# A change to a kernel

A Trainium2 kernel in Tile. Each change is traced through the code before it is run; then its result is given, and at the end why.

## The inputs

From the reference program:

~~~python
D_MODEL = 2048
BATCH = 1
SEQ = 256
DEPTH = 2
POOL_WINDOWS = (2, 4, 8, 16)
N_POOL_GROUPS = len(POOL_WINDOWS)
POOL_GROUP_DIM = D_MODEL // N_POOL_GROUPS
HEAD_DIM = 128
N_HEADS = D_MODEL // HEAD_DIM
DILATED_BRANCHES = ((128, 1), (512, 4), (2048, 16))
ATTN_BLOCK = 128
D_FF = 128 * ((8 * D_MODEL // 3 + 127) // 128)
CONV_WIDTH = 3
N_A_LAYERS = DEPTH // 2
N_B_LAYERS = DEPTH - N_A_LAYERS
DEEPNORM_ALPHA = (2.0 * DEPTH) ** 0.25
DEEPNORM_BETA = (8.0 * DEPTH) ** -0.25
LN_EPS = 1e-5
NEG_INF = -1e30
kernel_name = "yoco_pool_dilated_attn_convffn_deepnorm"
_drawn_inputs = setup_inputs
def setup_inputs(seed: int = 0) -> dict:
    key = jax.random.key(seed)
    ks = jax.random.split(key, 20)
    f32 = jnp.float32
    D, G, C, F = D_MODEL, N_POOL_GROUPS, POOL_GROUP_DIM, D_FF
    def nrm(k, shape, scale):
        return jax.random.normal(k, shape, f32) * scale
    return {
        "x": nrm(ks[0], (BATCH, SEQ, D), 1.0),
        "pool_w_in": nrm(ks[1], (N_A_LAYERS, D, D), D ** -0.5),
        "pool_w_grp": nrm(ks[2], (N_A_LAYERS, G, C, C), C ** -0.5),
        "pool_scale": 1.0 + nrm(ks[3], (N_A_LAYERS, D), 0.1),
        "pool_w_out": nrm(ks[4], (N_A_LAYERS, D, D), D ** -0.5 * DEEPNORM_BETA),
        "attn_w_q": nrm(ks[5], (N_B_LAYERS, D, D), D ** -0.5),
        "attn_w_o": nrm(ks[6], (N_B_LAYERS, D, D), D ** -0.5 * DEEPNORM_BETA),
        "shared_w_k": nrm(ks[7], (D, D), D ** -0.5),
        "shared_w_v": nrm(ks[8], (D, D), D ** -0.5 * DEEPNORM_BETA),
        "ffn_w_up": nrm(ks[9], (DEPTH, D, 2 * F), D ** -0.5 * DEEPNORM_BETA),
        "ffn_conv_w": nrm(ks[10], (DEPTH, CONV_WIDTH, 2 * F), CONV_WIDTH ** -0.5),
        "ffn_conv_b": nrm(ks[11], (DEPTH, 2 * F), 0.02),
        "ffn_w_down": nrm(ks[12], (DEPTH, F, D), F ** -0.5 * DEEPNORM_BETA),
        "ln1_g": 1.0 + nrm(ks[13], (DEPTH, D), 0.02),
        "ln1_b": nrm(ks[14], (DEPTH, D), 0.02),
        "ln2_g": 1.0 + nrm(ks[15], (DEPTH, D), 0.02),
        "ln2_b": nrm(ks[16], (DEPTH, D), 0.02),
    }
def setup_inputs(seed=0):
    import zlib
    import numpy as np
    out = dict(_drawn_inputs(seed))
    spreads = {}
    factors = {'ffn_conv_b': 8.0}
    for name, (base, spread) in spreads.items():
        noise = np.random.default_rng([zlib.crc32(name.encode()), seed]).standard_normal(out[name].shape)
        drawn = base * np.exp(spread * noise) if base else spread * noise
        out[name] = __import__('jax').numpy.asarray(drawn.astype(out[name].dtype))
    for name, factor in factors.items():
        out[name] = (out[name] * factor).astype(out[name].dtype)
    return out
~~~

## The kernel

This version passes the check below. Parts that the changes do not touch are left out, as marked.

~~~python
import math
from contextlib import ExitStack
import concourse.bass as bass
import concourse.tile as tile
from concourse import mybir
from concourse._compat import with_exitstack
from concourse.masks import make_identity
F32 = mybir.dt.float32
F32R = mybir.dt.float32r
I32 = mybir.dt.int32
AF = mybir.ActivationFunctionType
OP = mybir.AluOpType
AX = mybir.AxisListType
D = 2048
T = 256
P = 128
NQ = 4
FF = 5504
NF = FF // P
ALPHA = 4.0 ** 0.25
EPS = 1e-5
SP_AHEAD = 3
WARM = 5
WARM2 = 2
LD_AHEAD = 5
NEG = -1e30
@with_exitstack
def trunk(ctx: ExitStack, tc: tile.TileContext, x, pool_w_in, pool_w_grp, pool_scale, pool_w_out,
# ... lines 29 to 31 left out
    V, A, PE = nc.vector, nc.scalar, nc.tensor
    ctx.enter_context(tc.manual_schedule())
    const = ctx.enter_context(tc.tile_pool(name="const", bufs=1))
    rawp = ctx.enter_context(tc.tile_pool(name="rawp", bufs=3))
    wp = ctx.enter_context(tc.tile_pool(name="wp", bufs=SP_AHEAD + 1))
    xcp = ctx.enter_context(tc.tile_pool(name="xcp", bufs=7))
    hp = ctx.enter_context(tc.tile_pool(name="hp", bufs=5))
    lnp = ctx.enter_context(tc.tile_pool(name="lnp", bufs=1))
    psp = ctx.enter_context(tc.tile_pool(name="psp", bufs=8, space=bass.MemoryType.PSUM))
    def bank(nm):
        return psp.tile([P, 512], F32, name=nm, tag="ps")
    units = []
    state = {"loaded": 0, "split": 0, "done": 0}
    raw, wh, wl = {}, {}, {}
    pending, before = [], {}
    def pieces(i, nk):
        return [slice(k, k + 1) for k in range(nk)] if i < 4 else [slice(0, nk)]
    def do_load(i, part=None):
        src = units[i][0]
        if src is None:
            return
        nk, n = src.shape[0] // P, src.shape[1]
        if not part:
            raw[i] = rawp.tile([P, nk, n], F32, name=f"raw{i}", tag="raw")
        rows = src.rearrange("(k p) n -> p k n", p=P)
        ks = pieces(i, nk)
        for s in ks if part is None else ks[1:] if part else ks[:1]:
            nc.sync.dma_start(raw[i][:, s], rows[:, s])
    def do_split(i):
        if len(units[i]) > 3:
            return split_sums(i, units[i][3])
        r = raw.pop(i)
        shape = [P, r.shape[1], r.shape[2]]
        wh[i] = wp.tile(shape, F32R, name=f"wh{i}", tag="wh")
        wl[i] = wp.tile(shape, F32R, name=f"wl{i}", tag="wl")
        for j, s in enumerate(pieces(i, r.shape[1])):
            A.copy(wh[i][:, s], r[:, s])
            V.tensor_tensor(wl[i][:, s], r[:, s], wh[i][:, s].bitcast(F32), OP.subtract)
            if i == 0 and j == 0:
                x_quad(0, (1,))
    B1, B2, N1, N2 = slice(0, 2), slice(2, 4), slice(0, 256), slice(256, 512)
    def split_sums(i, kind):
        h = wh[i] = wp.tile([P, 4, 512], F32R, name=f"wh{i}", tag="wh")
        l = wl[i] = wp.tile([P, 4, 512], F32R, name=f"wl{i}", tag="wl")
# ... lines 76 to 92 left out
    def ahead(i):
        while state["loaded"] < min(len(units), i + LD_AHEAD + 1):
            do_load(state["loaded"])
            state["loaded"] += 1
        n = max(0, min(i - 1, SP_AHEAD) if i > 2 else 0)
        while state["split"] < min(len(units), i + n + 1):
            do_split(state["split"])
            state["split"] += 1
    def later(n, fn):
        if n == 0:
            fn()
        else:
            pending.append([n, fn])
    def run_units(upto):
        while state["done"] < upto:
# ... lines 108 to 118 left out
            for p in ready:
                p[1]()
            if post is not None:
                post()
            state["done"] += 1
    XW = T + 2
    def mm_quad(xq, ps, first, last, mode, mid, shifted):
        def go(h, l):
# ... lines 127 to 135 left out
            for i, (k, m) in enumerate(order):
                c = slice(m * P, (m + 1) * P)
                st, sp = first and k == 0, last and k == nk - 1
                if mode == "ab":
                    PE.matmul(ps[m], h[:, k, c], q[:, k, :, :T], start=st, stop=False)
                    PE.matmul(ps[m][:, :T], l[:, k, c], q[:, k, 0, :T], start=False, stop=sp and not shifted)
                else:
                    PE.matmul(ps[m][:, :n], h[:, k, c], q[:, k, 0, :n], start=st, stop=False)
                    PE.matmul(ps[m][:, :n], h[:, k, c], q[:, k, 1, :n], start=False, stop=False)
                    PE.matmul(ps[m][:, :n], l[:, k, c], q[:, k, 0, :n], start=False, stop=sp and not shifted)
                if sp and shifted:
                    PE.matmul(ps[m][:, :T], neg1, ST["cs"], start=False, stop=True)
                if mid is not None and i == 7:
                    mid()
        return go
    def group(w, r0s, c0, ncol, xqs, post, mode="ab", mids=(), shifted=False):
        ps = []
        for j, (r0, nr) in enumerate(r0s):
            last = j == len(r0s) - 1
            units.append((w[r0:r0 + nr, c0:c0 + ncol],
                          mm_quad(xqs[j], ps, j == 0, last, mode, mids[j] if j < len(mids) else None, shifted),
                          (lambda: post(ps)) if last else None))
    def group_tm(w, r0s, c0, ncol, xqs, post, apart=False, seven=(), early=None):
        ps, held = [], []
        def leave():
            early(*ps[2:4])
        def opened():
            ps.extend([bank("t0"), bank("t1")])
            if seven:
                ps.extend([bank("s2"), bank("s3")])
        opening, closing = (min(seven), max(seven)) if seven else (None, None)
        def mk_seven(kind, j):
            fst, fin, op, cl = j == 0, j == len(r0s) - 1, j == opening, j == closing
            def go(h, l):
                if kind == "a" and fst:
                    opened()
                x, sums = xqs[j](), seven[j]()
                def a(k, t):
                    return lambda hl, kk: x[:, k + kk, hl, t * P:t * P + P]
                def sm(i):
                    return lambda hl, kk: sums[i][hl][:, kk, :]
# ... lines 177 to 190 left out
        def go_t(h, l, q, t, j, to=None, c=slice(0, 512)):
            nk = h.shape[1]
            s = slice(t * P, t * P + P)
            to = ps[t] if to is None else to
            for k in range(nk):
                xh, xl = q[:, k, 0, s], q[:, k, 1, s]
                PE.matmul(to, xh, h[:, k, c], start=j == 0 and k == 0, stop=False)
                PE.matmul(to, xh, l[:, k, c], start=False, stop=False)
                PE.matmul(to, xl, h[:, k, c], start=False, stop=j == len(r0s) - 1 and k == nk - 1)
        def mk(j):
            def go(h, l):
# ... lines 202 to 205 left out
                held.append((h, l, xqs[j]()))
                if not apart:
                    for t in range(2):
                        go_t(*held[-1], t, j)
                    return
                go_t(*held[-1], 0, j)
                if j == len(r0s) - 1:
                    post(0, ps[0])
                    for half in range(2):
# ... lines 215 to 219 left out
        def done():
            if not apart:
                post(0, ps[0])
                if len(seven) < len(r0s):
                    post(1, ps[1])
                else:
                    post(1, ps[1], 0)
                for y, z in ST.pop("onto", ()):
                    nc.gpsimd.dma_start(y, z, accum_op=OP.add)
        for j, (r0, nr) in enumerate(r0s):
            src = w[r0:r0 + nr, c0:c0 + ncol]
            if j in seven:
                end = None if j < closing else leave if j < len(r0s) - 1 else lambda: (leave(), done())
                units.append((src, mk_seven("a", j), None, "a"))
                units.append((None, mk_seven("b", j), end, "b"))
                continue
            units.append((src, mk(j), done if j == len(r0s) - 1 else None))
    def quad_tile(nm):
        return xcp.tile([P, 4, 2, XW], F32R, name=nm, tag="xc")
    def lo_part(dst, src, n):
        V.tensor_tensor(dst[:, 0:n, 1, :T], src, dst[:, 0:n, 0, :T].bitcast(F32), OP.subtract)
    def split_act(dst, src):
        n = src.shape[1]
        A.copy(dst[:, 0:n, 0, :T], src)
        lo_part(dst, src, n)
    rows4 = [(512 * j, 512) for j in range(4)]
    pools = {}
    H, XC, XP, ST = {}, {}, {}, {}
    vec, cvec, gbx = [], [], {}
    ident = const.tile([P, P], F32, name="ident")
    onesd = const.tile([P, P], F32, name="onesd")
    neg1 = const.tile([P, P], F32R, name="neg1")
    ones4 = const.tile([P, P], F32R, name="ones4")
    epst = const.tile([P, 1], F32, name="epst")
    inv = const.tile([P, 1, 16], F32, name="inv")
    cnt = const.tile([P, 3, P], F32, name="cnt")
    negm = const.tile([P, 3, P], F32, name="negm")
    xsrcs = [lambda j=j: XC[j] for j in range(4)]
    psrcs = [lambda j=j: XP[j] for j in range(4)]
    def resid_last(c, first, lay, which, after):
        def post(ps):
            for m in range(4):
# ... lines 262 to 270 left out
            if c == 0:
                s = fold(H[0], None, "S0", F32R)
                later(1, lambda: shift(s, first, lay, which))
            elif c < 3:
                n = 3 if c == 1 and not first else 1
                later(n, lambda: stats(c))
                later(n + 1, lambda: xp(c, lay, which))
            else:
                folds(3)
                xp(3, lay, which)
                later(1, lambda: chain(ps[0], lay, which, after))
        return post
    def square(q, m):
        if m == 0:
            ST["sq"] = lnp.tile([P, 4, T], F32, name="sq", tag="sq")
        A.activation(ST["sq"][:, m:m + 2], H[q][:, m:m + 2], AF.Square)
    def fold(src, acc, nm, dt=F32):
        t2 = lnp.tile([P, 2, T], F32, name="fold2", tag="fold2")
        V.tensor_tensor(t2, src[:, 0:2, :], src[:, 2:4, :], OP.add)
        t1 = lnp.tile([P, T], dt, name=nm, tag=nm if acc is None and dt == F32 else "f1")
        V.tensor_tensor(t1, t2[:, 0, :], t2[:, 1, :], OP.add)
        if acc is None:
            return t1
        V.tensor_tensor(acc, acc, t1, OP.add)
        return acc
    def folds(q):
        ST["S"] = fold(H[q], ST["S"], "S")
        ST["Q"] = fold(ST["sq"], ST["Q"], "Q")
    def stats(q):
        square(q, 0)
        square(q, 2)
        folds(q)
    def shift(s, first, lay, which):
        ps = bank("shift")
        PE.matmul(ps[:, :T], ones4, s, start=True, stop=True)
        cs = lnp.tile([P, T], F32R, name="cs", tag="cs")
# ... lines 307 to 310 left out
        def one():
            V.tensor_tensor(H[0], H[0], cb, OP.subtract)
            if first:
                pre(1)
            stats(0)
        def two():
            xp(0, lay, which)
            if first:
                pre(2)
                pre(3)
        def pre(q):
            V.scalar_tensor_tensor(H[q], H[q], ALPHA, cb, op0=OP.mult, op1=OP.subtract)
        later(1, one)
        later(2, two)
    def xp(q, lay, which):
        g0 = 32 * which
        XP[q] = t = quad_tile("xp")
        for m in range(4):
            g = vec[lay][:, g0 + 4 * q + m:g0 + 4 * q + m + 1]
            A.activation(t[:, m, 0, :T], H[q][:, m, :], AF.Copy, scale=g)
            V.scalar_tensor_tensor(t[:, m, 1, :T], H[q][:, m, :], g, t[:, m, 0, :T].bitcast(F32),
                                   op0=OP.mult, op1=OP.subtract)
        A.copy(t[:, :, :, T:], gbx[lay, which][:, 4 * q:4 * q + 4].bitcast(F32))
    def chain(ps, lay, which, after):
        PE.matmul(ps[:, :T], onesd, ST["S"], start=True, stop=True)
        PE.matmul(ps[:, T:], onesd, ST["Q"], start=True, stop=True)
        rm = lnp.tile([P, 4, T], F32, name="rm", tag="sq")
# ... lines 338 to 341 left out
        A.activation(var, var, AF.Sqrt, bias=epst)
# ... lines 343 to 346 left out
        def norm(q):
            V.tensor_tensor(H[q], H[q], rb, OP.mult)
            V.tensor_tensor(H[q], H[q], mb, OP.subtract)
        def affine(q):
            XC[q] = quad_tile("xc")
            for m in range(4):
                j = 4 * q + m
                A.activation(H[q][:, m, :], H[q][:, m, :], AF.Identity,
                             scale=vec[lay][:, g0 + j:g0 + j + 1], bias=vec[lay][:, g0 + 16 + j:g0 + 17 + j])
            A.copy(XC[q][:, :, 0, :T], H[q])
        def lo(q):
            lo_part(XC[q], H[q], 4)
            if after is not None:
                later((8, 11, 14, 17)[q], lambda: after(q))
        norm(0)
        for q in range(4):
            if q > 0:
                later(1 + q, lambda q=q: lo(q - 1))
            later(1 + q, lambda q=q: affine(q))
            if q < 3:
                later(1 + q, lambda q=q: norm(q + 1))
        later(5, lambda: lo(3))
    def norm_evac(ps, nb, dst):
        wgb = lnp.tile([P, 4, 2], F32, name="wgb", tag="wgb", bufs=2)
        for m in range(nb):
            A.copy(wgb[:, m, :], ps[m][:, T:XW])
        for m0 in range(0, nb, 2):
            ts = [(m, dst(m)) for m in range(m0, min(nb, m0 + 2))]
            for m, t in ts:
                V.tensor_tensor(t, ps[m][:, :T], ST["rs"], OP.mult)
            for m, t in ts:
                V.scalar_tensor_tensor(t, ST["mr"], wgb[:, m, 0:1], t, op0=OP.mult, op1=OP.subtract)
                A.activation(t, t, AF.Identity, scale=-1.0, bias=wgb[:, m, 1:2])
    def turns(mark, n, nb):
        a, b = units[mark:mark + n], units[mark + n:mark + n + nb]
        units[mark:mark + n + nb] = a[:n - 1] + b[:1] + a[n - 1:] + b[1:]
    def add_last(w, rows, srcs, first, lay, which, after=None):
        for c in range(4):
            group(w, rows, 512 * c, 512, srcs, resid_last(c, first, lay, which, after),
                  mode="a" if c == 3 else "ab", shifted=c > 0 and not first)
    PADW = 16
    pooled_q, mixed_q = {}, {}
    def pool_post(g):
        def post(ps):
            pp = pools["pool"]
            w = 2 << g
            p = pools["pb"][g % 2]
            for m in range(4):
                A.copy(p[:, m, PADW:], ps[m][:, :T])
                if g < 3:
                    V.tensor_tensor(p[:, m, PADW:], p[:, m, PADW:], ps[m][:, T:], OP.add)
            cur, lo, sh = p, 0, 1
            while sh < w:
                nxt = pp.tile([P, 4, PADW + T], F32, name="sw", tag="sw", bufs=2)
                V.tensor_tensor(nxt[:, :, lo + sh:], cur[:, :, lo + sh:], cur[:, :, lo:PADW + T - sh], OP.add)
                cur, lo, sh = nxt, lo + sh, 2 * sh
            po = pp.tile([P, 4, PADW + T], F32, name="po", tag="sw", bufs=2)[:, :, :T]
            n = w - 1
            e = pp.tile([P, 4, 16], F32, name="edge", tag="edge", bufs=2)
            V.tensor_tensor(e[:, :, :n], cur[:, :, PADW:PADW + n], inv[:, :, :n].to_broadcast([P, 4, n]), OP.mult)
            V.tensor_tensor(po[:, :, :n], e[:, :, :n], p[:, :, PADW:PADW + n], OP.subtract)
            V.scalar_tensor_tensor(po[:, :, n:], cur[:, :, PADW + n:], 1.0 / w, p[:, :, PADW + n:],
                                   op0=OP.mult, op1=OP.subtract)
            def two():
                pooled_q[g] = quad_tile("pooled")
                split_act(pooled_q[g], po)
            later(1, two)
        return post
    def grp_post(g):
        def post(ps):
            mixed_q[g] = t = quad_tile("mixed")
            for m in range(4):
                sc = vec[0][:, 64 + 4 * g + m:65 + 4 * g + m]
                A.activation(t[:, m, 0, :T], ps[m][:, :T], AF.Copy, scale=sc)
                V.scalar_tensor_tensor(t[:, m, 1, :T], ps[m][:, :T], sc, t[:, m, 0, :T].bitcast(F32),
                                       op0=OP.mult, op1=OP.subtract)
        return post
    XIN = {}
    def x_quad(q, halves=(0, 1)):
        xin = XIN
        if halves[0] == 0:
            H[q] = hp.tile([P, 4, T], F32, name="h", tag="h")
            XC[q] = quad_tile("xc")
        for half in halves:
            ps = bank("xT")
            for kk in range(2):
                for t in range(2):
                    k = 2 * half + kk
                    PE.transpose(ps[:, kk * T + t * P:kk * T + t * P + P], xin[q, t][:, k * P:(k + 1) * P], ident)
            pv2 = ps.rearrange("p (k t) -> p k t", k=2)
            s = slice(2 * half, 2 * half + 2)
            A.copy(XC[q][:, s, 0, :T], pv2)
            V.tensor_tensor(XC[q][:, s, 1, :T], pv2, XC[q][:, s, 0, :T].bitcast(F32), OP.subtract)
            before.setdefault(min(q + 1, 3), []).append(lambda s=s, pv2=pv2: A.copy(H[q][:, s, :], pv2))
    def add_in(g, mids=()):
        group(pool_w_in[0], rows4, 512 * g, 512, xsrcs, pool_post(g), mode="a" if g == 3 else "ab", mids=mids)
    def add_grp(g):
        group(pool_w_grp[0, g], [(0, 512)], 0, 512, [lambda: pooled_q[g]], grp_post(g), mode="a")
    marks = []
    add_in(3, mids=[lambda q=q: x_quad(q) for q in (1, 2, 3)])
    add_in(2)
    add_grp(3)
    add_in(1)
    add_grp(2)
    add_in(0)
    add_grp(1)
    mark = len(units)
    add_last(pool_w_out[0], [(512 * j, 512) for j in (3, 2, 1, 0)], [lambda j=j: mixed_q[j] for j in (3, 2, 1, 0)],
             True, 0, 0, after=lambda q: to_tokens(q))
    outs = units[mark:]
    del units[mark:]
    units.extend(outs[:2])
    add_grp(0)
    units.extend([outs[2], outs[4], outs[3]] + outs[5:])
    marks.append(len(units))
    def ffn(lay):
        w_up, w_dn = ffn_w_up[lay], ffn_w_down[lay]
        gq, gates, xs = {}, {}, {}
        chunks = [(0, 3), (3, 6), (6, 8), (8, 11)]
        every = (0, 1, 2, 3)
        sevens = {q: every for q in range(8)}
        sevens[0] = sevens[3] = (2, 3)
        sets = {0: "C", 1: "A", 2: "B", 3: "C", 4: "A", 5: "B", 6: "A", 7: "B", 9: "A"}
        if lay == 1:
            sevens[9] = (0, 2)
        else:
            del sevens[7]
        free, done, own_at = {}, {}, {}
        def pads():
            u = pools["ffn"].tile([P, 4, 2 + T], F32, name="u", tag="t4")
            V.memset(u[:, :, 0:2], 0.0)
            return u
        def evac(ps, nb, mode):
            u = pads()
            if mode == "x":
                norm_evac(ps, nb, lambda m: u[:, m, 2:])
                return u
            for m in range(nb):
                A.copy(u[:, m, 2:], ps[m][:, T:])
                V.tensor_tensor(u[:, m, 2:], u[:, m, 2:], ps[m][:, :T], OP.add)
            return u
        def conv(u, blk0, nb, then, quick=False):
            cv = cvec[lay]
            c = pools["ffn"].tile([P, 4, T], F32, name="c", tag="t4")
            for m in range(nb):
                j = blk0 + m
                A.activation(c[:, m, :], u[:, m, 2:], AF.Identity, scale=cv[:, 2, j:j + 1], bias=cv[:, 3, j:j + 1])
            def tap(i, to):
                for m in range(nb):
                    j = blk0 + m
                    A.activation(to[:, m, :], u[:, m, i:i + T], AF.Copy, scale=cv[:, i, j:j + 1])
                V.tensor_tensor(c[:, :nb], c[:, :nb], to[:, :nb], OP.add)
            def second():
                tap(1, pools["ffn"].tile([P, 4, T], F32, name="a", tag="t4"))
            def third():
                tap(0, u[:, :, 0:T])
                then(c)
            for n, fn in ((1, second), (2, third)):
                later(0 if quick else n, fn)
        def gate_post(q, nb, mode):
            def post(ps):
                later(2 if mode == "x" else 0, lambda: gate_chain(q, nb, mode, ps))
            return post
        def gate_chain(q, nb, mode, ps):
                u = evac(ps, nb, mode)
                def gated(c):
                    def three():
                        A.activation(c[:, :nb], c[:, :nb], AF.Silu)
                        gates[q] = c
                    later(1, three)
                later(1, lambda: conv(u, 4 * q, nb, gated))
        def left_sums(q, s):
            where = sets[q]
            fp = pools["ffn"]
            pool, tag = {"A": (lnp, "sq"), "B": (hp, "h"), "C": (fp, "xsc")}[where]
            two = pool.tile([P, 2, 2, 2, P], F32R, name="xs01", tag=tag, bufs=1 if where == "C" else None)
            def apart():
                return [lnp.tile([P, 2, P], F32R, name=f"xs3{nm}", tag=nm) for nm in ("S", "Q")]
            if where == "B":
                one = apart()
            else:
                one = fp.tile([P, 2, 2, P], F32R, name="xs2", tag="xs" if where == "A" else "xsd", bufs=1)
                one = [one[:, 0], one[:, 1]]
            if q == 9:
                own = apart()
            else:
                own = [gq[q][:, 0:2, hl, P:T] for hl in range(2)]
            xs[q] = [[two[:, i, hl] for hl in range(2)] for i in range(2)] + [one, own]
            a11, a12, a21, a22 = (s[:, k:k + 2, t * P:t * P + P] for k, t in ((0, 0), (2, 0), (0, 1), (2, 1)))
            f = pools["ffn"].tile([P, 4, 2 + T], F32, name="f", tag="t4")[:, :, :T]
            d = [f[:, i].rearrange("p (k t) -> p k t", k=2) for i in range(4)]
            V.tensor_tensor(d[0], a21, a22, OP.add)
            V.tensor_tensor(d[1], d[0], a11, OP.subtract)
            V.tensor_tensor(d[2], a21, a11, OP.subtract)
            if q not in own_at:
                V.tensor_tensor(d[3], a12, d[1], OP.subtract)
            def rest():
                both = f[:, 0:2].rearrange("p s (k t) -> p s k t", k=2)
                halve([((two[:, :, 0], two[:, :, 1]), both), (one, d[2])] + [(own, d[3])] * (q not in own_at))
            def halve(vs):
                for v, src in vs:
                    A.copy(v[0], src)
                for v, src in vs:
                    V.tensor_tensor(v[1], src, v[0].bitcast(F32), OP.subtract)
            def last():
                f = pools["ffn"].tile([P, 4, 2 + T], F32, name="f", tag="t4")[:, :, :T]
                d = [f[:, i].rearrange("p (k t) -> p k t", k=2) for i in range(2)]
                for hl in range(2):
                    V.tensor_tensor(d[hl], gq[q][:, 2:4, hl, :P].bitcast(F32), two[:, 1, hl].bitcast(F32), OP.subtract)
                V.tensor_tensor(d[0], d[0], d[1], OP.add)
                halve([(own, d[0])])
            later(1, rest)
            if q in own_at:
                at(own_at[q], last)
        def val_post(q, nb, mode):
            def post(ps):
                later(1 if q == 0 else 0, lambda: val_chain(q, nb, mode, ps))
            return post
        def val_chain(q, nb, mode, ps):
            u = evac(ps, nb, mode)
            def valued(c):
                s = gates.pop(q)
                V.tensor_tensor(s[:, :nb], s[:, :nb], c[:, :nb], OP.mult)
                def three():
                    gq[q] = quad_tile("g")
                    split_act(gq[q], s[:, :nb])
                    if q in sevens:
                        left_sums(q, s)
                at(free.get(q, 0), three)
            after(done.get(q, 0) or state["done"] + (0 if q in (2, 5) or (q == 10 and lay == 0) else 1), lambda: conv(u, NF + 4 * q, nb, valued, q == 10))
        def after(u, fn):
            later(max(u - state["done"], 0), fn)
        def at(u, fn):
            later(max(u - state["done"], 1), fn)
        def up(q):
            nb = min(4, NF - 4 * q)
            x0 = q == 0
            mode = "x" if x0 else "ab"
            mark = len(units)
            group(w_up, rows4, 512 * q, nb * P, psrcs if x0 else xsrcs, gate_post(q, nb, mode),
                  mode=mode)
            group(w_up, rows4, FF + 512 * q, nb * P, xsrcs, val_post(q, nb, "ab"))
            us = units[mark:]
            del units[mark:]
            return us[:4], us[4:]
        def weave(us, ks):
            items = []
            for k in ks:
                if len(k) > 3 and k[3] == "b":
                    items[-1].append(k)
                else:
                    items.append([k])
            ends = []
            def put(item):
                units.extend(item)
                ends.append(len(units) - 1)
            for i, u in enumerate(us):
                if len(items) == 2 and i % 2 == 0:
                    put(items[i // 2])
                units.append(u)
                if len(items) > 2 and i > 0:
                    put(items[i - 1])
            return ends
        def down(n, last):
            qs = (7, 6) if n == 2 and lay == 0 else range(*chunks[n])
            rows = [(512 * q, min(512, FF - 512 * q)) for q in qs]
            srcs = [lambda q=q: gq[q] for q in qs]
            groups = []
            mark = len(units)
            for c in range(4):
                sv = {j: (lambda q=q: xs[q]) for j, q in enumerate(qs) if c in sevens.get(q, ())}
                group_tm(w_dn, rows, 512 * c, 512, srcs, tm_post(lay, n, c), apart=last and c == 3,
                         seven=sv, early=early_post(c, not last))
                groups.append(units[mark:])
                del units[mark:]
            return groups
        for q in range(3):
            for us in up(q):
                units.extend(us)
        for n in (0, 1):
            d = down(n, False)
            q = chunks[n + 1][0]
            ends = [weave(us, ks) for us, ks in zip(up(q) + up(q + 1), d)]
            free[q] = done[q + 1] = ends[3][-1]
            own_at[chunks[n][0]] = ends[1][0]
            if n == 0:
                for us in up(q + 2):
                    units.extend(us)
        d = down(2, False)
        for us, ks in zip(up(8) + up(9) + up(10), [()] + d + [()]):
            units.extend(us)
            units.extend(ks)
        free[9] = len(units) - 5
        mark = len(units)
        if lay == 0:
            rows = [(512 * q, min(512, FF - 512 * q)) for q in (8, 9, 10)]
            add_last(w_dn, rows, [lambda q=q: gq[q] for q in (8, 9, 10)], False, 0, 1)
            turns(mark, 3, 3)
        else:
            groups = down(3, True)
            for g in groups:
                units.extend(g)
            turns(mark, len(groups[0]), len(groups[1]))
    HT = {}
    def to_tokens(q):
        if q == 0:
            ST["hb"] = hp.tile([P, 4, T], F32, name="hb", tag="h")
        hb = ST["hb"]
        hf = hb.rearrange("p m t -> p (m t)")
        V.transpose(hf.rearrange("p (t m c) -> p m t c", t=2, m=4), H[q].rearrange("p m (t c) -> p m t c", t=2))
        def to():
            HT[q] = hp.tile([P, 4, T], F32, name="ht", tag="h").rearrange("p a t -> p (a t)").rearrange(
                "p (t c) -> p t c", t=2)
            return HT[q].rearrange("p t c -> p (t c)")
        moves(hf, to)
    def moves(fr, to):
        fr = fr.rearrange("p (k b j) -> p b k j", k=8, b=4)
        dst = []
        def part(i, n):
            if i == 0:
                dst.append(to().rearrange("p (k a j) -> p a k j", k=8, a=4))
            for ab in range(i, i + n):
                a, b = ab // 4, ab % 4
                nc.sync.dma_start(dst[0][32 * b:32 * b + 32, a], fr[32 * a:32 * a + 32, b])
        for k, (i, n) in enumerate(((0, 6), (6, 5), (11, 5))):
            later(k + 1, lambda i=i, n=n: part(i, n))
    def to_features(c):
        hb = hp.tile([P, 4, T], F32, name="hb", tag="h")
        hf = hb.rearrange("p m t -> p (m t)")
        V.transpose(hf.rearrange("p (m t c) -> p t m c", m=4, t=2), HT[c].rearrange("p t (m c) -> p t m c", m=4))
        def to():
            H[c] = hp.tile([P, 4, T], F32, name="h", tag="h")
            return H[c].rearrange("p m t -> p (m t)")
        moves(hf, to)
    def early_post(c, by_dma):
        def post(p16, p75):
            w = lnp.tile([P, 512], F32, name="w", tag="fold2")
            u = lnp.tile([P, 256], F32, name="u3", tag="f1")
# ... lines 685 to 689 left out
            if by_dma:
                u5 = lnp.tile([P, 256], F32, name="u5", tag="cs")
# ... lines 692 to 701 left out
    def tm_post(lay, n, c):
        parts = [slice(0, 256), slice(256, 512)]
        first, last = n == 0, n == 3
        def post(t, ps, half=None):
            y = HT[c][:, t, :]
            if lay == 0 and n == 2 and t == 1:
                later(3, lambda: to_features(c))
            if half is None and first:
# ... lines 710 to 715 left out
            else:
                V.tensor_tensor(y[:, parts[half]], y[:, parts[half]], ps[:, :256], OP.add)
            if not last:
                return
            if c == 0 and t == 0:
                ST["bn"] = lnp.tile([P, 2, 8, 6], F32, name="bn", tag="cs")
            for i in range(2) if half is None else (half,):
                V.bn_stats(ST["bn"][:, t, 2 * c + i, :], y[:, parts[i]])
            if c == 2 and t == 1:
                for nm, w in (("g", ln2_g), ("b", ln2_b)):
                    r = rawp.tile([P, 4, 512], F32, name=nm, tag="raw")
# ... lines 727 to 733 left out
        def store(by, cc, t, c=slice(0, 512)):
            by.dma_start(out[0, t * P:(t + 1) * P, 512 * cc:512 * cc + 512][:, c], HT[cc][:, t, c])
        def early():
            for t in range(2):
                for cc in range(3):
                    z = HT[cc][:, t, :]
                    V.tensor_tensor(z, z, ST["g"][:, cc, :], OP.mult)
        def finish0():
            mv = lnp.tile([P, 6], F32, name="mv", tag="mv", bufs=2)
# ... lines 743 to 749 left out
            w = lnp.tile([P, 2, 512], F32, name="w", tag="sq")
# ... lines 751 to 756 left out
            t = lnp.tile([P, 512], F32, name="w2", tag="fold2")
            V.scalar_tensor_tensor(t, g[2], mv[:, 4:5], b[2], op0=OP.mult, op1=OP.add)
            V.scalar_tensor_tensor(z[2], z[2], mv[:, 3:4], t, op0=OP.mult, op1=OP.add)
            for cc in (2, 0, 1):
                store(nc.sync, cc, 0)
        def finish1():
            mv = lnp.tile([P, 6], F32, name="mv", tag="mv", bufs=2)
            V.bn_aggr(mv[:, 0:2], ST["bn"][:, 1])
            z = [HT[cc][:, 1, :] for cc in range(4)]
            g, b = [ST["g"][:, cc, :] for cc in range(4)], [ST["b"][:, cc, :] for cc in range(4)]
            ps = [bank("gb") for cc in range(3)]
            for cc in range(3):
                PE.matmul(ps[cc], ident, b[cc], start=True, stop=False)
            A.activation(mv[:, 2:3], mv[:, 1:2], AF.Sqrt, bias=epst)
            V.reciprocal(mv[:, 3:4], mv[:, 2:3])
            V.scalar_tensor_tensor(mv[:, 4:5], mv[:, 0:1], -1.0, mv[:, 3:4], op0=OP.mult, op1=OP.mult)
            dg = lnp.tile([P, P], F32, name="dg", tag="f1")
            V.tensor_scalar(dg, ident, mv[:, 4:5], None, op0=OP.mult)
            for cc in range(3):
                PE.matmul(ps[cc], dg, g[cc], start=False, stop=True)
            V.scalar_tensor_tensor(z[3], z[3], mv[:, 0:1], g[3], op0=OP.subtract, op1=OP.mult)
            V.scalar_tensor_tensor(z[3], z[3], mv[:, 3:4], b[3], op0=OP.mult, op1=OP.add)
            store(nc.scalar, 3, 1)
            for cc in range(2):
                V.scalar_tensor_tensor(z[cc], z[cc], mv[:, 3:4], ps[cc], op0=OP.mult, op1=OP.add)
                store((nc.sync, nc.scalar)[cc], cc, 1)
            for by, c in zip((nc.sync, nc.scalar), parts):
                V.scalar_tensor_tensor(z[2][:, c], z[2][:, c], mv[:, 3:4], ps[2][:, c], op0=OP.mult, op1=OP.add)
                store(by, 2, 1, c)
        return post
    ffn(0)
    marks.append(len(units))
    scale = 1.0 / math.sqrt(P)
    qk, pr, oq, pT, vts = {}, {}, {}, {}, {}
    def v_tile(c):
        if c not in vts:
            vts[c] = pools["attn"].tile([P, 2, 512], F32, name="vt", tag="vt")
        return vts[c][:, 0, :], vts[c][:, 1, :]
    def v_post(c):
        def post(t, ps):
            v = v_tile(c)[t]
            if c > 0:
                V.tensor_tensor(v, v, ps, OP.add)
            elif t == 0:
                A.copy(v, ps)
            else:
                V.tensor_copy(v, ps)
            if t == 1 and c == 3:
                later(1, lambda: transposes(c, (0, 1)))
                later(2, lambda: transposes(c, (2, 3)))
                later(2, lambda: outputs(c, (0, 1)))
                later(3, lambda: outputs(c, (2, 3)))
        return post
    def v_early(c):
        def early(p16, p75):
            v0, v1 = v_tile(c)
            left, right = v0[:, :256], v0[:, 256:]
            A.copy(left, p16[:, :256])
            V.tensor_tensor(right, left, p16[:, 256:], OP.add)
            V.tensor_tensor(v1[:, :256], right, p75[:, :256], OP.add)
            V.tensor_tensor(right, right, p75[:, 256:], OP.add)
            V.tensor_tensor(v1[:, 256:], v1[:, :256], p75[:, 256:], OP.add)
        return early
    vsums = {}
    def v_sums(q, then):
        ap = pools["attn"]
        x = H[q]
        a11, a12, a21, a22 = (x[:, k:k + 2, t * P:t * P + P] for k, t in ((0, 0), (2, 0), (0, 1), (2, 1)))
        f = ap.tile([P, 4, T], F32, name="f", tag="k")
        d = [f[:, i].rearrange("p (k t) -> p k t", k=2) for i in range(4)]
        V.tensor_tensor(d[0], a21, a22, OP.add)
        V.tensor_tensor(d[1], d[0], a11, OP.subtract)
        V.tensor_tensor(d[2], a21, a11, OP.subtract)
        V.tensor_tensor(d[3], a12, d[1], OP.subtract)
        def rest():
            if q < 3:
                t = quad_tile("xsum")
                vsums[q] = [[t[:, i, hl, :T].rearrange("p (k t) -> p k t", k=2) for hl in range(2)] for i in range(4)]
                split_act(t, f)
                then()
                return
            w = lnp.tile([P, 2, T], F32R, name="vs0", tag="fold2")
            z = ap.tile([P, 2, T], F32R, name="vs3", tag="vs3")
            vs = [[w[:, 0], w[:, 1]], [z[:, 0], z[:, 1]]]
            for pair in (("S", "Q"), ("cs", "f1")):
                vs.append([lnp.tile([P, T], F32R, name=f"vs{nm}", tag=nm) for nm in pair])
            for i, v in enumerate(vs):
                A.copy(v[0], f[:, i])
            for i, v in enumerate(vs):
                V.tensor_tensor(v[1], f[:, i], v[0].bitcast(F32), OP.subtract)
            vsums[q] = [[u.rearrange("p (k t) -> p k t", k=2) for u in v] for v in vs]
            then()
        later(1, rest)
    def qk_post(nm, hq):
        def post(ps):
            later(2 if hq == 0 and nm == "k" else 0, lambda: evac(ps))
        def evac(ps):
            ap = pools["attn"]
            o = ap.tile([P, 4, T], F32, name=nm, tag=nm)
            qk[nm] = o
            if hq == 0 and nm == "k":
                norm_evac(ps, 4, lambda m: o[:, m, :])
            else:
                for m in range(4):
                    A.copy(o[:, m, :], ps[m][:, T:])
                    V.tensor_tensor(o[:, m, :], o[:, m, :], ps[m][:, :T], OP.add)
            if nm == "q":
                later(2, lambda: scores(hq, range(0, 2)))
                later(3, lambda: scores(hq, range(2, 4)))
                if hq < 3:
                    later(4, lambda: blocks(hq, (0, 1)))
                    later(7, lambda: blocks(hq, (2, 3)))
                    later(8, lambda: outputs(hq, (0, 1)))
                    later(11, lambda: outputs(hq, (2, 3)))
                if hq == 0:
                    later(4, lambda: v_sums(3, lambda: v_sums(1, lambda: v_sums(2, lambda: None))))
        return post
    def scores(hq, ms):
        ap = pools["attn"]
        for m in ms:
            ps = bank("s")
            q, k = qk["q"][:, m, :], qk["k"][:, m, :]
            PE.matmul(ps[:, 0:P], q[:, :P], k[:, :P], start=True, stop=True)
            PE.matmul(ps[:, P:3 * P], q[:, P:], k, start=True, stop=True)
            if m % 2 == 0:
                two = ap.tile([P, 2, 3, P], F32, name="p", tag="p", bufs=2)
            s = two[:, m % 2]
            sf, nf, cf = (t.rearrange("p a b -> p (a b)") for t in (s, negm, cnt))
            V.scalar_tensor_tensor(sf, ps[:, :3 * P], scale, nf, op0=OP.mult, op1=OP.add)
            mx = ap.tile([P, 6], F32, name="mx", tag="mx", bufs=4)
            parts = ((0, slice(0, P)), (1, slice(P, 3 * P)))
            for t, sl in parts:
                V.tensor_reduce(mx[:, t:t + 1], sf[:, sl], AX.X, OP.max)
            V.tensor_scalar(mx[:, 2:4], mx[:, 0:2], -1.0, None, op0=OP.mult)
            for t, sl in parts:
                A.activation(sf[:, sl], sf[:, sl], AF.Exp, bias=mx[:, 2 + t:3 + t])
            pr[hq, m] = (s, mx, two)
        for m in ms:
            s, mx, _ = pr[hq, m]
            sf, cf = (t.rearrange("p a b -> p (a b)") for t in (s, cnt))
            for t, sl in parts:
                V.scalar_tensor_tensor(sf[:, sl], sf[:, sl], 1.0, cf[:, sl], op0=OP.mult, op1=OP.mult,
                                       accum_out=mx[:, 4 + t:5 + t])
            V.reciprocal(mx[:, 0:2], mx[:, 4:6])
            for t, sl in parts:
                V.tensor_scalar(sf[:, sl], sf[:, sl], mx[:, t:t + 1], None, op0=OP.mult)
    def turned(hq, ms):
        pool, tag = (pools["attn"], "pT") if ms[0] == 0 else (lnp, "sq")
        t = pool.tile([P, 2, 3 * P], F32, name="pTs", tag=tag)
        for m in ms:
            pT[hq, m] = t[:, m % 2]
        return t
    def transposes(hq, ms):
        t = turned(hq, ms)
        for m in ms:
            ps = bank("pT")
            s = pr.pop((hq, m))[0]
            for i in range(3):
                PE.transpose(ps[:, i * P:(i + 1) * P], s[:, i, :], ident)
            A.copy(t[:, m % 2], ps[:, :3 * P])
    def blocks(hq, ms):
        two = pr.pop((hq, ms[0]))[2]
        pr.pop((hq, ms[1]))
        b = hp.tile([P, 6 * P], F32, name="pb", tag="h")
        V.transpose(b, two.rearrange("p h s k -> p (h s k)"))
        t = turned(hq, ms)
        to = t.rearrange("p h s -> p (h s)").rearrange("p (k a j) -> p a k j", k=6, a=4)
        fr = b.rearrange("p (k b j) -> p b k j", k=6, b=4)
        def move(rows):
            for i in rows:
                for j in range(4):
                    nc.sync.dma_start(to[32 * j:32 * j + 32, i], fr[32 * i:32 * i + 32, j])
        later(1, lambda: move((0, 1)))
        later(2, lambda: move((2, 3)))
    def outputs(hq, ms):
        if ms[0] == 0:
            oq[hq] = quad_tile("o")
        vt = vts[hq]
        for m in ms:
            hd = slice(m * P, (m + 1) * P)
            ps = bank("o")
            t = pT.pop((hq, m))
            PE.matmul(ps[:, :T], vt[:, 0, hd], t[:, :T], start=True, stop=False)
            PE.matmul(ps[:, P:T], vt[:, 1, hd], t[:, T:], start=False, stop=True)
            A.copy(oq[hq][:, m, 0, :T], ps[:, :T])
            V.tensor_tensor(oq[hq][:, m, 1, :T], ps[:, :T], oq[hq][:, m, 0, :T].bitcast(F32), OP.subtract)
    def v_group(hq):
        js = (0, 1, 2, 3)
        seven = {0: (), 1: (1, 2, 3), 2: (1, 2, 3), 3: (3,)}[hq]
        group_tm(shared_w_v, rows4, 512 * hq, 512, xsrcs, v_post(hq),
                 seven={j: (lambda j=j: vsums[j]) for j in js if j in seven}, early=v_early(hq))
    for hq in range(4):
        x0 = hq == 0
        group(shared_w_k, rows4, 512 * hq, 512, psrcs if x0 else xsrcs, qk_post("k", hq), mode="x" if x0 else "ab")
        if hq in (1, 2):
            v_group(hq)
        group(attn_w_q[0], rows4, 512 * hq, 512, xsrcs, qk_post("q", hq))
        if hq in (0, 3):
            v_group(hq)
    add_last(attn_w_o[0], rows4, [lambda j=j: oq[j] for j in range(4)], True, 1, 0, after=to_tokens)
    marks.append(len(units))
    ffn(1)
    marks.append(len(units))
    with tc.tile_pool(name="start", bufs=1) as stp:
        one1 = stp.tile([P, P], F32, name="one1")
        for q in range(NQ):
            for t in range(2):
                XIN[q, t] = stp.tile([P, 512], F32, name=f"xin{q}{t}")
            halves = [slice(0, 256), slice(256, 512)] if q == 0 else [slice(0, 512)]
            for i, h in enumerate(halves):
                for t in range(2):
                    nc.sync.dma_start(XIN[q, t][:, h], x[0, t * P:(t + 1) * P, 512 * q:512 * q + 512][:, h])
                if q == 0:
                    do_load(0, i)
            if q in (1, 2):
                do_load(q)
            if q < 3:
                state["loaded"] = q + 1
            if q == 0:
# ... lines 976 to 983 left out
        A.activation(ones4, one1, AF.Copy, scale=4.0 / D)
# ... lines 985 to 992 left out
    with tc.tile_pool(name="pool", bufs=1) as pp:
        pools["pool"] = pp
        pools["pb"] = [pp.tile([P, 4, PADW + T], F32, name=f"pb{i}") for i in range(2)]
# ... lines 996 to 998 left out
        for l in range(2):
            n = 80 if l == 0 else 64
            r = pp.tile([80, P], F32, name=f"vrow{l}")
# ... lines 1002 to 1006 left out
            cr = pp.tile([2 * NF, 4, P], F32, name=f"crow{l}")
# ... lines 1008 to 1010 left out
        def late_consts(l):
# ... lines 1012 to 1014 left out
            t = const.tile([P, 80], F32, name=f"vec{l}")
            A.copy(t[:, :n], ps[:, :n])
            vec.append(t)
            for which in ((0, 1) if l == 0 else (0,)):
                gx = const.tile([P, 16, 2, 2], F32R, name=f"gb{l}{which}")
# ... lines 1020 to 1026 left out
            t = const.tile([P, 4, 2 * NF], F32, name=f"cv{l}")
            A.copy(t, ps.rearrange("p (j c) -> p j c", j=4)[:, :, :2 * NF])
            cvec.append(t)
        def masks(i):
            both = lnp.tile([P, 4, T], F32, name="dist", tag="sq")
            dist, fm = (both[:, j, :P] for j in range(2))
            two = lnp.tile([P, 2, T], I32, name="idist", tag="fold2")
# ... lines 1034 to 1053 left out
    with tc.tile_pool(name="ffn0", bufs=4) as fp:
        pools["ffn"] = fp
        run_units(marks[1])
    with tc.tile_pool(name="attn", bufs=1) as ap:
        pools["attn"] = ap
        run_units(marks[2])
    with tc.tile_pool(name="ffn1", bufs=4) as fp:
        pools["ffn"] = fp
        run_units(marks[3])
_INS = ["x", "pool_w_in", "pool_w_grp", "pool_scale", "pool_w_out", "attn_w_q", "attn_w_o", "shared_w_k",
        "shared_w_v", "ffn_w_up", "ffn_conv_w", "ffn_conv_b", "ffn_w_down", "ln1_g", "ln1_b", "ln2_g", "ln2_b"]
_OUTS = [((1, 256, 2048), "float32")]
def kernel(**inputs):
# ... lines 1067 to 1073 left out
    for name in _INS:
        a = _np.ascontiguousarray(inputs[name])
        arrays[f"in_{name}_dram"] = a
        args.append(nc.dram_tensor(f"in_{name}_dram", a.shape, _mybir.dt.from_np(a.dtype), kind="ExternalInput").ap())
    for i, (shape, dtype) in enumerate(_OUTS):
        dt = _mybir.dt.from_np(_np.dtype(dtype))
        args.append(nc.dram_tensor(f"out_{i}_dram", shape, dt, kind="ExternalOutput").ap())
    with _tile.TileContext(nc) as tc:
        trunk(tc, *args)
    r = _run(nc, [arrays], core_ids=[0])
    got = tuple(r.results[0][f"out_{i}_dram"] for i in range(len(_OUTS)))
    return got[0]
~~~

## The check

Each version is built for the chip and then run in the instruction-level simulator with its race detector on. The run must end, and the outputs must be finite and agree with the reference within bounds. A version can fail by a data race, a semaphore race, a deadlock, NaN or inf, wrong values, a read of memory that it has not written, or a refusal by the build. The simulator fills memory that was never written with NaN and refuses most reads of bytes that still belong to an earlier tile. Tile gives a tile its slot at its first write; tiles of one tag take their slots in the order in which the code first writes them, while other ready work may be reordered; a deadlock over slots is found when the kernel is built. The race detector takes semaphore waits and drains, with what follows from them, as order. Queue order serves between TensorE's matmuls and transposes, except in the row-tile case below; on another engine it does not order a compute instruction's write after an earlier compute instruction's read, whatever the distance. It also counts as data races, when nothing orders them, two engines on one PSUM bank and 32-partition quadrant, reads included; two matmuls from different row tiles of one tiling mode into one bank and quadrant; and two Pool instructions in which different Q7 cores both read or both write the same 16 partitions, the cores being counted from each operand's start partition. A wait on an engine's compute instruction covers its earlier compute instructions. Most reads of SBUF or PSUM bytes last written under another tensor's name are refused, padding included.

## Change 1, to the kernel above

~~~diff
--- before.py
+++ after.py
@@ -466,11 +466,11 @@
         every = (0, 1, 2, 3)
         sevens = {q: every for q in range(8)}
         sevens[0] = sevens[3] = (2, 3)
-        sets = {0: "C", 1: "A", 2: "B", 3: "C", 4: "A", 5: "B", 6: "A", 7: "B", 9: "A"}
+        sets = {0: "C", 1: "A", 2: "B", 3: "C", 4: "A", 5: "B", 6: "A", 7: "CB"[lay], 9: "A"}
         if lay == 1:
             sevens[9] = (0, 2)
         else:
-            del sevens[7]
+            sevens[7] = (0, 1)
         free, done, own_at = {}, {}, {}
         def pads():
             u = pools["ffn"].tile([P, 4, 2 + T], F32, name="u", tag="t4")
@@ -527,7 +527,7 @@
             else:
                 one = fp.tile([P, 2, 2, P], F32R, name="xs2", tag="xs" if where == "A" else "xsd", bufs=1)
                 one = [one[:, 0], one[:, 1]]
-            if q == 9:
+            if len(sevens[q]) < 4 and q not in own_at:
                 own = apart()
             else:
                 own = [gq[q][:, 0:2, hl, P:T] for hl in range(2)]
@@ -866,8 +866,8 @@
                 if hq < 3:
                     later(4, lambda: blocks(hq, (0, 1)))
                     later(7, lambda: blocks(hq, (2, 3)))
-                    later(8, lambda: outputs(hq, (0, 1)))
-                    later(11, lambda: outputs(hq, (2, 3)))
+                    later(11 if hq == 1 else 8, lambda: outputs(hq, (0, 1)))
+                    later(13 if hq == 1 else 11, lambda: outputs(hq, (2, 3)))
                 if hq == 0:
                     later(4, lambda: v_sums(3, lambda: v_sums(1, lambda: v_sums(2, lambda: None))))
         return post
~~~

### Trace

1. The hunks.
 - `sets[7]` becomes "C" in layer 0 ("B" stays in layer 1): tags `xsc`, `xsd`.
 - Layer 0 has `sevens[7] = (0, 1)` in place of a deletion: down(2) columns 0 and 1, sums of q=7.
 - `own = apart()` now depends on `len(sevens[q]) < 4 and q not in own_at`: lnp tags `S`, `Q`.
 - For hq=1, `outputs` moves from 8 and 11 units after the q group to 11 and 13: reads of `vts[1]`, `pT`, and PSUM banks tagged `ps`.

2. Hunk 1, tags. In layer 0, `xsc` and `xsd` serve q=0, 3 and now 7. q=3's last readers are in down(1). `free[q] = done[q + 1] = ends[3][-1]` gives done[7] = E, the last unit of down(1). conv(7) runs at E, third at E+2, `three` with left_sums at E+3, `rest` at E+4. All come after q=3's readers. Both tags already exist in this pool, with equal shapes, so there is no growth.

3. Hunk 1, the consumer. Layer 0 takes `qs = (7, 6)`. Columns 0 and 1 have seven={0,1}, four units each; columns 2 and 3 keep {1}, three units. d0 starts at E+9, after the eight units of up(8), so xs[7] (E+4) is written first. With all rows seven, `post(1, ps[1], 0)` reads only `ps[:, :256]`; layer 1's down(2) takes the same branch. Bodies of mk_seven and early_post are partly left out. `free[9] = len(units) - 5` still names the last unit of d3, since the final up part has four units.

4. Do `to_features` calls collide on the five `h` slots? Gaps between the ends of d0, d1, d2 and d3 are 8, 7 and 7 units; one conversion finishes its third part three units after it starts. They do not collide.

5. Hunk 2. own_at = {0, 3}, filled while units are built, before left_sums runs. q=0 and 3 therefore keep their place in gq; q=9 in layer 1 still uses apart; q=7 in layer 0 uses `S`/`Q`. The previous holders are q=5's `one` (set B), last read at E. q=7 writes at E+4 and is last read in d1. The next folds into `S` belong to add_last, later. `halve` writes own from d[3], because 7 is not in own_at. This hunk holds.

6. Hunk 3, timeline. Let u be the last unit of the q group of hq=1. qk_post calls evac directly there, so `later(n, ...)` fires at u+n. This convention agrees with `at(u, fn)`, which counts `u - state["done"]`; the counting lines of run_units are partly left out, but `for p in ready` stands before `post()`.
 For hq=2 the units are: k group u+1..u+4; `v_group(2)` with seven (1, 2, 3), i.e. 1 + 3·2 = 7 units, u+5..u+11; q group u+12..u+15.

7. pT: blocks(1, (0,1)) at u+4 and (2,3) at u+7. The next turned tiles come from blocks(2, ·) at u+15+4 = u+19 and later. Reads at u+11 and u+13 precede them, and follow the moves at u+5..u+9. No clash.

8. What about V? `vts[c] = pools["attn"].tile(..., tag="vt")` sits in a pool with bufs=1 and gives no bufs of its own: one slot. For c=2, closing = 3 is the last row, so `leave(), done()` run as the post of u+11. `leave` calls v_early(2), whose `A.copy(left, p16[:, :256])` is the first write of vts[2] and takes the slot.
 Before the change, outputs(1, (2,3)) fired at u+11 in the ready list, just ahead of that post. Now it fires at u+13 and reads `vt[:, 0, hd]` of vts[1], in code order after the write of vts[2].

9. Can that resolve? The A.copy needs the slot of vts[1], released only after the matmuls of outputs(1, (2,3)). Those follow on TensorE behind u+12 and u+13 and need a bank. The v group holds four banks (t0, t1, s2, s3), which only v_early and v_post empty; the q group of hq=2 opened four more at u+12. That is eight of eight, so `bank("o")` needs a bank whose readers stand behind the blocked A.copy. The cycle closes: slot waits for matmul, matmul waits for bank, bank waits for copy. The copy is also written earlier than the accesses that would release its slot.

10. hq=0 and 2 keep 8 and 11. hq=0: k1 4 units plus v_group(1) 7 units end at 4+7 = 11 past q0 plus v_group(0)'s 4 units, so they are clear.

11. Weighing: layer-0 sums for q=7 fit their slots and timing. Delaying the second half of hq=1's outputs to 13 passes the one-slot `vt` handover at 11. The forecast is a slot deadlock found at build, on every schedule.

Verdict before the run: it deadlocks (chance of passing: 5 in 100).

### Result

The version deadlocked.

~~~text
DeadlockException: Deadlock detected!
Tile vt_10889 (needed by I-10890, InstTensorCopy from kernel.py::814) is waiting for a slot of tag 'vt' (without tag= or offset=, a tile's tag is its name) of pool 'attn' (bufs=1); all of that tag's slots are held by vt_10229.
Tile raw238_10939 (needed by I-10940, InstDMACopy from kernel.py::59) is waiting for a slot of tag 'raw' of pool 'rawp' (bufs=3); all of that tag's slots are held by raw235_10824, raw236_10848, raw237_10897.
Tile o_10977 (needed by I-10978, InstMatmult from kernel.py::939) is waiting for a slot of tag 'ps' of pool 'psp' (bufs=8); all of that tag's slots are held by acc_10903, acc_10904, acc_10905, acc_10906, s2_10648, s3_10649, t0_10646, t1_10647.
If the tiles on a line above must be live at the same time, raise bufs= for their tag or give some of them another tag.
  line 1081, in kernel: with _tile.TileContext(nc) as tc:
~~~

## Trying a fix

Steps 8 and 9 found this fault: vt_10889, asked for by the copy at line 814, waits on vt_10229, while o_10977 finds all eight `ps` banks held. The 13 in hunk 3 sets it off. The repair must read `vts[1]` by u+11.

~~~diff
--- before.py
+++ after.py
@@ -868,5 +868,5 @@
                     later(7, lambda: blocks(hq, (2, 3)))
                     later(11 if hq == 1 else 8, lambda: outputs(hq, (0, 1)))
-                    later(13 if hq == 1 else 11, lambda: outputs(hq, (2, 3)))
+                    later(11, lambda: outputs(hq, (2, 3)))
                 if hq == 0:
                     later(4, lambda: v_sums(3, lambda: v_sums(1, lambda: v_sums(2, lambda: None))))
~~~

Both halves of `outputs(1, ...)` now run at u+11, ahead of the post that writes `vts[2]`, and the first half keeps its delay from 8. Four `o` banks beside t0, t1, s2 and s3 make eight, and their readers do not wait for the new `vt`. `oq[1]` can take the `xc` slot of `vsums[1]`, last read at u+7. The remaining risk is a value or race fault in the layer-0 sums, whose bodies are partly left out. Chance of passing: 84 in 100.

The patched version passed the check.

The run confirms that reading `vts[1]` at u+11 breaks the cycle, and the build no longer deadlocks; the patched version was not run on a chip. The patch cures the fault and gives up the two-unit delay of the second half. "Must read `vts[1]` by u+11" is too strong: a second `vt` slot could serve too, space allowing. No run tested a hunk alone, so none is proven separately.

## Why change 1 failed

The rule comes from the check: a tile takes its slot at its first write, and tiles of one tag are first written in code order. With one slot, a read of the old tile that is written after the new tile's first write can still end the wait only if nothing it needs stands behind that write. Here the late matmuls needed an `o` bank, and all eight banks were held: t0, t1, s2 and s3 waited for readers at or behind the blocked copy, and the q group of hq=2 held the other four. Before the change, the ready list protected these lines: at u+11 it wrote the last reads just ahead of the post that runs `leave(), done()`. The waits at 8 and 11 both ended by then.

On a chip. The build stops while the instructions are being ordered, so no program exists and nothing reaches a chip.

The trace in hindsight. The forecast was right, by the true cause. Step 8 decided it, and step 9's bank count agrees with the message. Step 10 also holds: the first write of `vts[1]` falls 4 + 4 + 7 = 15 units after the q group of hq=0, past 8 and 11.

Step 6 leaned on left-out lines of run_units for the firing unit, and step 3 on parts of mk_seven and early_post. Step 4 counted unit gaps but listed no `h` slot holders. The patched version leaves the first two hunks of change 1 as they are and passes, so the layer-0 doubts of steps 2 to 5 are settled for the check.

To carry over. When a change delays reads of a tile whose tag has one slot, count units to the next tile's first write, and check that every delayed read is still written before it, including the ready-list-before-post order inside the same unit. A read written after it is safe from this deadlock only if the read can run without anything that waits behind that write, such as a PSUM bank; otherwise move the read or add a slot.
